# A change to a kernel

A Trainium2 kernel in Tile. Each change is traced through the code before it is run; then its result is given, and at the end why.

## The inputs

From the reference program:

~~~python
D_MODEL = 1024
BATCH = 1
SEQ = 512
DEPTH = 2
N_MIXERS = 2
RMS_EPS = 1e-6
ROPE_THETA = 10000.0
Q_BLOCK = 128
MAX_POS_OFFSET = 4096
DA_HEADS = 8
DA_QK_DIM = 64
DA_V_DIM = 2 * DA_QK_DIM
DA_WIDTH = DA_HEADS * DA_V_DIM
MLA_HEADS = 8
MLA_Q_LORA = 384
MLA_KV_LORA = 256
MLA_NOPE = 128
MLA_ROPE = 64
MLA_V = 128
MLA_WIDTH = MLA_HEADS * MLA_V
MLA_IN = MLA_Q_LORA + MLA_KV_LORA + MLA_ROPE + MLA_WIDTH
DEPTH_2 = 1
D_MIX = D_MODEL
HEAD_DIM = 64
D_ATTN = D_MIX // 2
N_HEADS = D_ATTN // HEAD_DIM
D_CONV = D_MIX - D_ATTN
D_IN = 3 * D_ATTN + 2 * D_CONV
CONV_WIDTH = 31
DILATED_BRANCHES = ((128, 1), (512, 4), (2048, 16))
ATTN_BLOCK = 128
N_GROUPS = 4
EXPERTS_PER_GROUP = 8
N_EXPERTS = N_GROUPS * EXPERTS_PER_GROUP
TOP_K_INNER = 2
D_EXPERT = D_MODEL // 2
MOE_BLOCK = 256
NORM_EPS = 1e-6
N_MOD = 6
_drawn_inputs = setup_inputs
def setup_inputs(seed=0):
    out = dict(first_inputs(seed))
    for name, value in second_inputs(seed + 1).items():
        if name != "x":
            out[name + "_2"] = value
    return out
def setup_inputs(seed=0):
    import zlib
    import numpy as np
    out = dict(_drawn_inputs(seed))
    spreads = {}
    factors = {'norm_g0': 4.371,
     'lam_q1': 4.156,
     'lam_k1': 5.876,
     'lam_q2': 8.0,
     'lam_k2': 8.0,
     'subln_g': 5.071,
     'ada_b1': 3.972,
     'norm_g1': 7.307,
     'q_a_norm_g': 8.0,
     'kv_a_norm_g': 6.588,
     'b_mod_2': 4.143,
     'g_norm1_2': 8.0,
     'conv_b_2': 8.0,
     'conv_ln_g_2': 8.0,
     'conv_ln_b_2': 8.0,
     'g_norm2_2': 4.768,
     'b_router_group_2': 5.712,
     'b_router_expert_2': 8.0}
    for name, (base, spread) in spreads.items():
        noise = np.random.default_rng([zlib.crc32(name.encode()), seed]).standard_normal(out[name].shape)
        drawn = base * np.exp(spread * noise) if base else spread * noise
        out[name] = __import__('jax').numpy.asarray(drawn.astype(out[name].dtype))
    for name, factor in factors.items():
        out[name] = (out[name] * factor).astype(out[name].dtype)
    return out
~~~

## The kernel

This version passes the check below. Parts that the changes do not touch are left out, as marked.

~~~python
import math
from contextlib import ExitStack
import numpy as np
import concourse.bass as bass
import concourse.tile as tile
from concourse import mybir
from concourse._compat import with_exitstack
from concourse.masks import make_identity
F32 = mybir.dt.float32
F32R = mybir.dt.float32r
I32 = mybir.dt.int32
AF = mybir.ActivationFunctionType
# ... lines 13 to 15 left out
P = 128
D = 1024
S = 512
KT = D // P
TT = S // P
# ... lines 21 to 33 left out
def packed_constants():
# ... lines 35 to 46 left out
    for j in range(2):
        for i in range(TT):
            k[:, K_AID + 4 * j + i] = j * S + i * P + np.arange(P) + 1
    half = 32
    inv = np.power(10000.0, -np.arange(half) / half).astype(np.float32)
    k[:, K_INV] = np.tile(inv, 4)
    for i in range(8):
        k[np.arange(P), K_DIAG + i * P + np.arange(P)] = -8.0 * 2.0 ** -(i + 1)
    return k
class Block:
    def __init__(self, ctx, tc, I, out):
        self.tc, self.nc, self.I, self.out = tc, tc.nc, I, out
        self.const = ctx.enter_context(tc.tile_pool(name="const", bufs=1))
        self.ps = ctx.enter_context(tc.tile_pool(name="ps", bufs=1, space=PSUM))
        self.dram = ctx.enter_context(tc.tile_pool(name="dram", bufs=1, space=bass.MemoryType.DRAM))
        self.later = []
# ... lines 63 to 69 stand in the diff
        self.win = [mybir.EngineType.Activation, mybir.EngineType.DVE]
    def bank(self, tag, bufs):
        return self.ps.tile([P, 512], F32, tag=tag, bufs=bufs, name="ps_" + tag)
    def mm(self):
        return self.bank("mm", 4)
    def sc(self):
        return self.bank("sc", 2)
    def tp(self):
        return self.bank("tp", 1)
    def pv(self):
        return self.bank("pv", 1)
    def ring(self):
        self.nring += 1
        more = self.wr2 is not None and self.nring % (self.nraw + 4) >= self.nraw
        pool, bufs = (self.wr2, 4) if more else (self.wr, self.nraw)
        return pool.tile([P, 1024], F32, tag="raw", name="raw", bufs=bufs)
    def load_raw(self, src):
        dims = list(src.shape[1:])
        raw = self.ring()
# ... lines 89 to 98 left out
    def split_w(self, raw, perm=None):
        nc = self.nc
        kt, n = raw.shape[1:]
        hi = self.wr.tile([P, 512], F32R, tag="hi", name="hi")[:, :kt * n].rearrange("p (k n) -> p k n", k=kt)
        lo = self.wr.tile([P, 512], F32R, tag="lo", name="lo")[:, :kt * n].rearrange("p (k n) -> p k n", k=kt)
        if perm is None:
            nc.scalar.copy(hi, raw)
            nc.gpsimd.tensor_tensor(lo, raw, hi, op=ALU.subtract)
        else:
            m, t, i = perm
            r = raw.rearrange("p k (m t i) -> p k m t i", m=m, t=t)
            for j in range(t):
                f = lambda x: x[:, :, j * m * i:(j + 1) * m * i].rearrange("p k (m i) -> p k m i", m=m)
                nc.scalar.copy(f(hi), r[:, :, :, j])
                nc.gpsimd.tensor_tensor(f(lo), r[:, :, :, j], f(hi), op=ALU.subtract)
        return hi, lo
    def weights(self, src, perm=None, seen=None):
        kt = src.shape[1]
        n = int(np.prod(src.shape[2:]))
        big, small = max(1, 1024 // n), max(1, 512 // n)
        for k0 in range(0, kt, big):
            kb = min(big, kt - k0)
            raw = self.load_raw(src[:, k0:k0 + kb])
            for k1 in range(0, kb, small):
# ... lines 123 to 125 left out
                hi, lo = self.split_w(raw[:, k1:k1 + kn, :], perm)
                yield k0 + k1, kn, hi, lo
    def proj_f(self, tiles, src, rhs, perm=None, seen=None):
        nc = self.nc
        kt = src.shape[1]
        w = int(np.prod(src.shape[2:])) // len(tiles)
        for k0, kn, hi, lo in self.weights(src, perm, seen):
            for i, t in enumerate(tiles):
                for k in range(kn):
                    rh, rl = rhs(k0 + k)
                    wh, wl = hi[:, k, i * w:(i + 1) * w], lo[:, k, i * w:(i + 1) * w]
                    first, last = k0 + k == 0, k0 + k == kt - 1
# ... lines 138 to 141 left out
    def scaled(self, pool, A):
        nc = self.nc
        hh = pool.tile([P, KT, S], F32R, tag="hh", name="xh")
        hl = pool.tile([P, KT, S], F32R, tag="hl", name="xl")
# ... lines 146 to 150 left out
    def proj_x(self, src, rhs, B):
# ... lines 152 to 160 left out
        self.drain(self.proj_f(t, src, rhs, seen=seen))
# ... lines 162 to 164 left out
    def proj_t(self, tiles, src, lhs):
        nc = self.nc
        kt = src.shape[1]
        for t in tiles:
            nc.tensor.matmul(t, self.zrow[:, 0:P], self.zrow, start=True, stop=True)
        for k0, kn, hi, lo in self.weights(src):
            for tt in range(TT):
                o = tiles[tt // 2][:, (tt % 2) * 256:(tt % 2) * 256 + 256]
                for k in range(kn):
                    xh, xl = lhs(k0 + k)
                    xh, xl = xh[:, tt * P:(tt + 1) * P], xl[:, tt * P:(tt + 1) * P]
                    wh, wl = hi[:, k, :], lo[:, k, :]
# ... lines 177 to 180 left out
    def acc_t(self, tiles, wts, kt, lhs):
        nc = self.nc
        for tt in range(TT):
            o = tiles[tt // 2][:, (tt % 2) * 256:(tt % 2) * 256 + 256]
            for k in range(kt):
                xh, xl = lhs(k)
                xh, xl = xh[:, tt * P:(tt + 1) * P], xl[:, tt * P:(tt + 1) * P]
                wh, wl = wts(k)
# ... lines 189 to 192 left out
    def split_x(self, hi, lo, src, lo_eng=None):
        nc = self.nc
        nc.scalar.copy(hi, src)
        (lo_eng or nc.vector).tensor_tensor(lo, src, hi, op=ALU.subtract)
    def split_p(self, hi, lo, src, parts=None):
# ... lines 198 to 202 left out
    def setup(self):
        nc, I, const = self.nc, self.I, self.const
        self.ident = const.tile([P, P], F32, name="ident")
# ... lines 206 to 214 left out
        self.silu = [const.tile([P, KT], F32, name=f"silu{i}") for i in range(2)]
        def columns(pool, names, dma, name):
            rows = []
            prow = pool.tile([P, P], F32, name=name)
            at = 0
# ... lines 220 to 321 left out
    def square(self, acc, t, scale=1.0, tag="acc0", bufs=1, add=None, sq=None):
# ... lines 323 to 330 left out
        (add or nc.vector).tensor_tensor(acc, acc, sq, op=ALU.add)
# ... lines 332 to 334 left out
        for i, acc in enumerate(accs):
# ... lines 336 to 341 left out
    def rstd(self, acc, n, eps=EPS, sums=None):
        V = self.nc.vector
# ... lines 344 to 354 left out
        for tt in range(TT):
# ... lines 356 to 359 left out
        V = self.nc.vector
# ... lines 361 to 366 left out
        for _ in range(3):
# ... lines 368 to 371 left out
    def make_h(self, pool, src, rstd, A, B):
        h, steps = self.h_steps(pool, src, rstd, A, B)
        self.drain(steps)
        return h
    def h_steps(self, pool, src, rstd, A, B):
        nc = self.nc
        hh = pool.tile([P, KT, S], F32R, tag="hh", name="hh")
        hl = pool.tile([P, KT, S], F32R, tag="hl", name="hl")
        def steps():
# ... lines 381 to 388 left out
    def rope(self, a, b, rows, pool, twice=False):
# ... lines 390 to 400 left out
        hl = pool.tile([P, 3, 1024], F32R, tag="rhl", name="rhl", bufs=1)
# ... lines 402 to 417 left out
        for kt in range(nk):
# ... lines 419 to 421 left out
    def residual(self, parts, src, gate, x, done=None, early=False, last=None):
        nc = self.nc
        def product(t, w, rhs, ks, start, stop):
            for f2 in range(2):
                for k in ks:
                    rh, rl = rhs(k)
                    wh, wl = (a[:, k, f2 * P:(f2 + 1) * P] for a in w)
                    nc.tensor.matmul(t[f2], wh, rh, start=start and k == ks[0], stop=False)
                    nc.tensor.matmul(t[f2], wh, rl, start=False, stop=False)
                    nc.tensor.matmul(t[f2], wl, rh, start=False, stop=stop and k == ks[-1])
# ... lines 432 to 445 left out
        for half in range(2):
# ... lines 447 to 471 left out
        I = self.I
# ... lines 473 to 480 left out
    def drain(*gens):
        for g in gens:
            for _ in g:
                pass
# ... lines 485 to 498 left out
        while name not in self.mods:
# ... lines 500 to 502 left out
        for _ in range(n):
# ... lines 504 to 512 left out
        for _ in steps:
# ... lines 514 to 527 left out
    def layer0(self):
        nc, tc, I = self.nc, self.tc, self.I
        w = I["w_in0"].rearrange("(k p) f -> p k f", p=P)
        with tc.tile_pool(name="da", bufs=1) as pl, tc.tile_pool(name="dar", bufs=2) as pr:
            units = [{} for _ in range(4)]
            h = self.first_unit(units[0], w, pl, pr)
            with tc.tile_pool(name="sp", bufs=1, side="right") as self.sp:
                self.drain(self.more)
# ... lines 536 to 545 left out
            A = self.affine(self.col["norm_g1"], self.mod("ada1")[:, 8:16], "A1")
# ... lines 547 to 552 left out
        self.acc = [None] if scale is None else [None, None]
# ... lines 554 to 567 left out
    def x_norm(self, out):
        self.drain(out)
# ... lines 570 to 574 left out
        self.rx = self.tmp.tile([P, 512], F32, tag="on", name="rx", bufs=1)
# ... lines 576 to 589 left out
    def da_rope(self, U, part, t, pr):
        hl = self.rope(t[0], t[1], P, pr, twice=(part == 1))
# ... lines 592 to 601 left out
    def first_unit(self, U, w, pl, pr):
        nc, I = self.nc, self.I
        V = nc.vector
        ada = self.const.tile([P, 16], F32, name="ada0")
        A = self.const.tile([P, KT], F32, name="A0")
# ... lines 607 to 609 left out
        h, steps = self.h_steps(pl, self.xT, self.rstd0, A, ada)
# ... lines 611 to 615 left out
        rows = {}
# ... lines 617 to 650 left out
        for j in range(4):
# ... lines 652 to 657 left out
            for part in range(2):
                hi, lo = self.split_w(rqk[:, :, 256 * part:256 * part + 256], (4, 2, 32))
                for i in range(2):
                    for k in range(2):
                        rh, rl = h(2 * j + k)
                        wh, wl = hi[:, k, i * P:(i + 1) * P], lo[:, k, i * P:(i + 1) * P]
                        t, first, last = qk[part][i], j + k == 0, 2 * j + k == KT - 1
# ... lines 665 to 667 left out
            hi, lo = self.split_w(rv[:, j % 2 * 2:j % 2 * 2 + 2, :])
            for tt in range(TT):
                o = vt[tt // 2][:, (tt % 2) * 256:(tt % 2) * 256 + 256]
                for k in range(2):
                    xh, xl = (x[:, tt * P:(tt + 1) * P] for x in h(2 * j + k))
                    wh, wl = hi[:, k, :], lo[:, k, :]
# ... lines 674 to 693 left out
        for kt in range(4):
# ... lines 695 to 698 left out
    def da_att(self, U, u, pl, pr):
# ... lines 700 to 732 left out
        def finish(i):
# ... lines 734 to 743 left out
            if qt == 3:
                o = out["o"]
                on = self.tmp.tile([P, 512], F32, tag="on", name="on", bufs=1)
                acc = self.square(None, o, tag="acc1")
                y = []
                def norm():
                    y.append(self.rstd(acc, 128, sums=sums[hd]))
                    self.drain(U["z"])
                    nc.vector.scalar_tensor_tensor(on, o, self.subg, U["zs"][:, hd, :], op0=ALU.mult, op1=ALU.mult)
                def gated():
                    nc.vector.tensor_tensor(on, on, self.rspread(y[0]), op=ALU.mult)
                    self.split_x(oh[:, hd, :], ol[:, hd, :], on)
# ... lines 756 to 764 left out
    def layer1(self):
        nc, tc, I = self.nc, self.tc, self.I
        w = I["w_in1"].rearrange("(k p) f -> p k f", p=P)
        self.phase = 1
        with tc.tile_pool(name="la", bufs=1) as pl:
# ... lines 770 to 775 left out
            rr = rope.enter_context(tc.tile_pool(name="lrope", bufs=2, side="right"))
            with tc.tile_pool(name="lraw", bufs=1) as pr:
                for name, c0, n, g in (("c", 384, 2, "kv_a_norm_g"), ("q", 0, 3, "q_a_norm_g")):
# ... lines 779 to 786 left out
                    for i in range(0, n if name == "q" else 0, 2):
                        m = min(2, n - i)
                        t = [self.mm() for _ in range(m)]
                        self.drain(self.proj_f(t, w[:, :, c0 + i * P:c0 + (i + m) * P], h))
# ... lines 791 to 794 left out
                    if name == "q":
                        t = self.mm()
                        self.drain(self.proj_f([t], w[:, :, 640:704], h))
# ... lines 798 to 809 left out
                    if name == "q":
# ... lines 811 to 813 left out
                        self.drain(units[0]["z"])
                    lat[name] = lambda k, lh=lh, ll=ll: (lh[:, k, :], ll[:, k, :])
            with ExitStack() as st:
                prs = [st.enter_context(tc.tile_pool(name="lar0", bufs=1))]
                for g in range(2):
                    a, b = self.mm(), self.mm()
                    self.drain(self.proj_f([a, b], wq[:, :, 4 * g:4 * g + 4, 128:192], lat["q"], perm=(4, 2, 32)))
                    hl = self.rope(a, b, P, rr)
                    for m in range(4):
                        self.move_q(qps[:, 4 * g + m, :], hl[32 * m:32 * m + 32])
                self.drain(self.la_proj(units[0], 0, lat, pl, prs[0]))
                self.pull_mods(2)
                rope.close()
                prs.append(st.enter_context(tc.tile_pool(name="lar1", bufs=1)))
# ... lines 828 to 838 left out
                self.drain(self.la_out(units[3], 3, self.x_done(None, self.col["final_norm_g"], prs[0])))
    def la_proj(self, U, hp, lat, pl, pr):
        nc, I = self.nc, self.I
# ... lines 842 to 870 left out
    def la_att(self, U, hp, kps, pl, pr):
# ... lines 872 to 898 left out
        def finish(i):
# ... lines 900 to 909 left out
            if qt == 3:
                self.drain(U["z"])
                on = self.tmp.tile([P, 512], F32, tag="on", name="on", bufs=1)
# ... lines 913 to 917 left out
    def block2(self):
        nc, tc, I = self.nc, self.tc, self.I
        w = I["w_in_2"][0].rearrange("(k p) f -> p k f", p=P)
        wo = I["w_out_2"][0]
        V = nc.vector
# ... lines 923 to 930 left out
        rx = self.tmp.tile([P, 512], F32, tag="on", name="rx", bufs=1)
        nc.scalar.copy(rx, self.rspread(y12))
        A = self.affine(self.col["g_norm1_2"], self.mod("mod0")[:, 8:16], "A2")
        V.tensor_tensor(A, A, g, op=ALU.mult)
        hp = self.hp
        with tc.tile_pool(name="dl", bufs=1) as pl, tc.tile_pool(name="dlr", bufs=2) as pr:
# ... lines 937 to 957 left out
            self.drain(self.conv_in(0, y, w, h, pl, pr))
            for c in (1, 2, 3):
                self.mix(self.conv_in(c, y, w, h, pl, pr), 2.6)
                self.drain(conv[c - 1])
# ... lines 962 to 975 left out
            self.drain(conv)
# ... lines 977 to 980 left out
            parts = [(0, lambda k: (oh[:, k, :], ol[:, k, :]))]
# ... lines 982 to 1003 left out
        for _ in att:
# ... lines 1005 to 1034 left out
        acc = self.mm()
# ... lines 1036 to 1044 left out
        acc = self.mm()
# ... lines 1046 to 1058 left out
        yh = pl.tile([P, 8, 512], F32R, tag="hh", name="yh")
        yl = pl.tile([P, 8, 512], F32R, tag="hl", name="yl")
# ... lines 1061 to 1065 left out
            th = self.tmp.tile([P, 512], F32, tag="on", name="th", bufs=1)
# ... lines 1067 to 1080 left out
    def dl_qk(self, U, j, w, h, pl, pr):
# ... lines 1082 to 1084 left out
        for part in range(2):
            t = self.mm()
            yield from self.proj_f([t], w[:, :, part * 512 + j * P:part * 512 + j * P + P], h)
            hl = pr.tile([P, 3, 512], F32R, tag="dhl", name="dhl")
# ... lines 1089 to 1098 left out
    def dl_att(self, U, j, o_parts, pr, dist, cnt, diag):
# ... lines 1100 to 1125 left out
        def finish(i):
# ... lines 1127 to 1135 left out
            self.transpose_p(pp.pop(i), nk, ph[:, :nk, qc], pq[:, :nk, qc])
            if qt % 2:
                for kt in range(nk):
                    q0 = P if kt == qt else 0
                    oc = o[:, qt // 2 * 256 + q0:qt // 2 * 256 + 256]
                    a, b = vh[:, kt, :], vl[:, kt, :]
                    nc.tensor.matmul(oc, a, ph[:, kt, q0:], start=(kt == 0), stop=False)
                    nc.tensor.matmul(oc, a, pq[:, kt, q0:], start=False, stop=False)
                    nc.tensor.matmul(oc, b, ph[:, kt, q0:], start=False, stop=(kt == qt))
            if qt == 3:
                r = slice(64 * m, 64 * m + 64)
                self.split_x(oh[r], ol[r], o[r, :])
        yield from self.pipeline(8, score, soft, finish)
    def router_weights(self, pl):
        nc, I, const = self.nc, self.I, self.const
        self.A3 = self.affine(self.col["g_norm2_2"], self.mod("mod2")[:, 0:8], "A3")
        wr = pl.tile([P, 2, KT, 36], F32, name="wrt")
# ... lines 1153 to 1158 left out
        col = lambda c: c.unsqueeze(2).broadcast_to([P, KT, 36])
        nc.vector.tensor_tensor(wb, w, col(self.mod("mod1")[:, 8:16]), op=ALU.mult)
        nc.vector.tensor_tensor(w, w, col(self.A3), op=ALU.mult)
        t = self.tp()
        for k in range(KT):
            nc.tensor.matmul(t[:, 0:36], self.ones[1], wb[:, k, :], start=(k == 0), stop=(k == KT - 1))
        nc.vector.tensor_tensor(self.lb, self.lb, t[:, 0:36], op=ALU.add)
        self.lw = w
    def logits(self, k):
        nc = self.nc
        if k == 0:
            self.lg = self.sc()
            nc.tensor.matmul(self.lg, self.zrow[:, 0:P], self.zrow, start=True, stop=True)
        for tt in range(TT):
            nc.tensor.matmul(self.lg[:, tt * 36:tt * 36 + 36], self.xT[:, k, tt * P:(tt + 1) * P], self.lw[:, k, :],
                             start=False, stop=(k == KT - 1), skip_group_check=True)
    def route(self, pl, rp):
        nc, const = self.nc, self.const
        V = nc.vector
# ... lines 1178 to 1192 stand in the diff
            n[0] += 1
            return pool.tile(shape, F32, name=f"r{n[0]}")
        def bc(a, shape):
            return a.broadcast_to(shape)
        T3 = [P, TT, 32]
        L = new([P, TT, 36], pl)
        V.tensor_tensor(L, self.lg[:, :TT * 36].rearrange("p (t f) -> p t f", t=TT), bc(y.unsqueeze(2), [P, TT, 36]),
                        op=ALU.mult)
        V.tensor_tensor(L, L, bc(self.lb.unsqueeze(1), [P, TT, 36]), op=ALU.add)
        G, E = L[:, :, 0:4], L[:, :, 4:36]
        def first_max(src, w, oh):
            m, b, eq = new([P, TT], pl), new([P, TT], pl), new([P, TT, w])
# ... lines 1205 to 1211 left out
        gm, _ = first_max(G, 4, og)
        off = new([P, TT, 4])
        V.tensor_scalar(off, og, 1.0, HUGE, op0=ALU.subtract, op1=ALU.mult)
# ... lines 1215 to 1231 left out
        pp = self.sc()
# ... lines 1233 to 1238 left out
        V.reduce_sum(rk, t4, axis=AX.X)
        V.tensor_scalar(rb, rk, 63.5, 1.0 / 128.0, op0=ALU.subtract, op1=ALU.mult)
        V.tensor_scalar(rb, rb, MAGIC, None, op0=ALU.add)
        V.tensor_scalar(rb, rb, MAGIC, None, op0=ALU.subtract)
# ... lines 1243 to 1258 left out
    def slots_of(self, rp, bc, K, R):
        nc, V = self.nc, self.nc.vector
        G, gm, m, b, oh, C, ls, rk = (R[x] for x in ("G", "gm", "m", "b", "oh", "C", "ls", "rk"))
        n = [0]
        def new(shape):
            n[0] += 1
            return rp.tile(shape, F32, name=f"s{n[0]}")
# ... lines 1266 to 1269 left out
        V.tensor_tensor(gd, G, bc(gm.unsqueeze(2), [P, TT, 4]), op=ALU.subtract)
        nc.scalar.activation(gd, gd, AF.Exp)
        V.reduce_sum(pg, gd, axis=AX.X)
        V.reciprocal(pg, pg)
        e2 = new([P, TT])
        V.tensor_tensor(e2, m[1], m[0], op=ALU.subtract)
        nc.scalar.activation(e2, e2, AF.Exp)
        r = new([P, TT])
        V.tensor_scalar(r, e2, 1.0, None, op0=ALU.add)
# ... lines 1279 to 1315 left out
        V.tensor_tensor(b7, i7, bc(end.unsqueeze(1), [1, 7, 32]), op=ALU.is_lt)
        V.tensor_tensor(a7, a7, b7, op=ALU.mult)
# ... lines 1318 to 1320 left out
        V.tensor_scalar(b7, i7, 128.0, 128.0, op0=ALU.mult, op1=ALU.add)
        V.tensor_tensor(b7, b7, bc(s32.unsqueeze(1), [1, 7, 32]), op=ALU.add)
        V.tensor_tensor(b7, b7, a7, op=ALU.mult)
# ... lines 1324 to 1338 left out
        pos, ov, an, sl, blk = (new([P, 2, TT]) for _ in range(5))
        V.tensor_tensor(pos, rk, st, op=ALU.subtract)
        tiles_over(ov, pos, [P, 2, TT])
        V.scalar_tensor_tensor(sl, ov, -128.0, pos, op0=ALU.mult, op1=ALU.add)
        V.tensor_scalar(an, ov, 0.0, None, op0=ALU.is_gt)
        V.tensor_tensor(bs, bs, ov, op=ALU.add)
        V.tensor_tensor(bs, bs, eid, op=ALU.subtract)
        V.scalar_tensor_tensor(bs, bs, 31.0, an, op0=ALU.add, op1=ALU.mult)
        V.tensor_tensor(blk, eid, bs, op=ALU.add)
        tb = self.sc()
        for j in range(2):
            os_ = rp.tile([P, TT, P], F32, tag="os", name="os", bufs=1)
            V.tensor_tensor(os_, bc(K(K_IOTA, 128).unsqueeze(1), [P, TT, P]), bc(sl[:, j, :].unsqueeze(2), [P, TT, P]),
                            op=ALU.is_equal)
            obk = rp.tile([P, TT, 40], F32, tag="obk", name="obk", bufs=1)
            V.tensor_tensor(obk, bc(K(K_IOTA, 40).unsqueeze(1), [P, TT, 40]),
                            bc(blk[:, j, :].unsqueeze(2), [P, TT, 40]), op=ALU.is_equal)
            vals = rp.tile([P, TT, 2, 40], F32, tag="vals", name="vals", bufs=1)
# ... lines 1357 to 1361 left out
        V.tensor_copy(self.slot_w, tb[:, 40:80])
        em_ = new([P, 40])
        V.tensor_scalar(em_, tb[:, 0:40], 0.0, 65536.0, op0=ALU.is_equal, op1=ALU.mult)
        V.scalar_tensor_tensor(self.slots, tb[:, 0:40], -1.0, em_, op0=ALU.add, op1=ALU.add)
    def h2_rows(self, y):
        nc = self.nc
        rp = self.right.enter_context(self.tc.tile_pool(name="rt0", bufs=1, side="right"))
        dg = rp.tile([P, KT, P], F32, name="dga")
        for k in range(KT):
            nc.scalar.activation(dg[:, k, :], self.ident, AF.Copy, scale=self.A3[:, k:k + 1])
        brow = rp.tile([P, D], F32, name="brow")
        self.row(brow, self.mod("mod1")[:, 8:16])
        for tt in range(TT):
            ht = rp.tile([P, D], F32, tag="htok", name="htok", bufs=4)
            for f in range(2):
                t = self.mm()
                for k in range(4):
                    nc.tensor.matmul(t[:, k * P:(k + 1) * P], self.xT[:, 4 * f + k, tt * P:(tt + 1) * P],
                                     dg[:, 4 * f + k, :], start=True, stop=True)
                fs = slice(f * 512, f * 512 + 512)
                if f and tt < 2:
                    nc.vector.scalar_tensor_tensor(ht[:, fs], t, y[:, tt:tt + 1], brow[:, fs], op0=ALU.mult, op1=ALU.add)
                else:
# ... lines 1385 to 1398 stand in the diff
        plan = [(0, c) for c in ("g0", "u0", "g1", "u1")]
        for e in range(32):
            nxt = [] if e == 31 else [(e + 1, c) for c in ("g0", "u0", "g1", "u1")]
            if e == 30:
                plan += nxt + [(e, "d0"), (e, "d1")]
            else:
                plan += nxt[0:2] + [(e, "d0")] + nxt[2:3] + [(e, "d1")] + nxt[3:4]
        with tc.tile_pool(name="moe", bufs=1) as pl, ExitStack() as st:
            self.mraw = [st.enter_context(tc.tile_pool(name="mraw", bufs=1))]
            self.loaded, self.split = {}, {}
            def stream():
# ... lines 1410 to 1412 left out
            self.loads = stream()
            next(out)
            for _ in range(self.npre):
                next(self.loads)
            self.drain(out)
# ... lines 1418 to 1423 left out
            self.gt2 = pl.tile([P, D], F32, name="gt2")
            self.mhl = st.enter_context(tc.tile_pool(name="mhl", bufs=self.nmhl))
            with tc.tile_pool(name="rt", bufs=1) as rp:
                rest = self.route(pl, rp)
                self.split = {(0, "g0"): list(self.halves(0, "g0"))}
                for _ in range(self.nmraw[0] - self.npre):
                    next(self.loads)
                self.right.close()
            pr = st.enter_context(tc.tile_pool(name="moeh", bufs=1, side="right"))
            hs = pr.tile([P, KT, 2 * S + P], F32, name="hs", bufs=1)
            self.mraw.append(st.enter_context(tc.tile_pool(name="mraw2", bufs=1)))
            with tc.tile_pool(name="moer", bufs=2) as pr:
                self.mr, self.late = pr, {}
                rows = self.sort_rows(hs, pl, pr)
                next(rows)
                nc.gpsimd.memset(hs[:, :, 2 * S:], 0.0)
                cur = self.gate_up(0, hs[:, :, 0:P], pr)
                with tc.tile_pool(name="rl", bufs=1, side="right") as rp:
                    rest(rp)
                for _ in cur[0]:
# ... lines 1444 to 1477 stand in the diff
        raw = self.raw_tile(self.nload % sum(self.nmraw) >= self.nmraw[0])
# ... lines 1479 to 1485 stand in the diff
        hi = self.mhl.tile([P, 1024], F32R, tag="hi", name="mhi")
        lo = self.mhl.tile([P, 1024], F32R, tag="lo", name="mlo")
        hi = hi.rearrange("p (k n) -> p k n", k=raw.shape[1])
        lo = lo.rearrange("p (k n) -> p k n", k=raw.shape[1])
        nc.scalar.copy(hi, raw)
        nc.vector.tensor_tensor(lo, raw, hi, op=ALU.subtract)
        return hi, lo
    def chunk(self, e, c):
        while (e, c) not in self.loaded:
            next(self.loads)
        return self.loaded.pop((e, c))
    def sort_rows(self, hs, pl, pr):
        nc = self.nc
        def gather(b, gx):
            nc.gpsimd.indirect_dma_start(out=gx, out_offset=None, in_=self.h2d[:, :],
                                         in_offset=bass.IndirectOffsetOnAxis(ap=self.order[:, b:b + 1], axis=0),
                                         bounds_check=S - 1, oob_is_err=False)
        def turn(b, gx):
# ... lines 1504 to 1511 stand in the diff
        gx = {}
        def get(b):
            if b < 2 or b > 5:
                gx[b] = pl.tile([P, D], F32, tag="y", name="gx", bufs=2)
            elif b < 4:
                gx[b] = raw[:, b % 2 * D:b % 2 * D + D]
            else:
                g = pr.tile([P, KT, P], F32R, tag=("gh", "gl")[b % 2], name="gx")
                gx[b] = g.rearrange("p k s -> p (k s)").bitcast(F32)
            gather(b, gx[b])
        raw = self.raw_tile(1)
        for b in range(6):
            get(b)
        for b in range(8):
            turn(b, gx.pop(b))
            if b < 2:
                get(b + 6)
            yield
    def halves(self, e, c):
        if (e, c) in self.split:
            yield from self.split.pop((e, c))
        elif e == "v":
# ... lines 1534 to 1542 stand in the diff
            k = raw.shape[1] // 2
            for half in range(2):
                yield self.split_m(raw[:, k * half:k * half + k, :])
    def gate_up(self, e, win, pr):
        nc = self.nc
        gh = pr.tile([P, KT, P], F32R, tag="gh", name="gh")
        gl = pr.tile([P, KT, P], F32R, tag="gl", name="gl")
        self.split_x(gh, gl, win)
        acc = [self.mm(), self.mm()]
        def steps():
            for c in ("g0", "u0", "g1", "u1"):
                a = acc[c[0] == "u"]
                for half, (hi, lo) in enumerate(self.halves(e, c)):
                    for k in range(2):
                        kt = 4 * int(c[1]) + 2 * half + k
                        nc.tensor.matmul(a, gh[:, kt, :], hi[:, k, :], start=(kt == 0), stop=False)
                        nc.tensor.matmul(a, gl[:, kt, :], hi[:, k, :], start=False, stop=False)
                        nc.tensor.matmul(a, gh[:, kt, :], lo[:, k, :], start=False, stop=(kt == KT - 1))
                    yield
        return steps(), acc
    def hidden(self, acc, sw, pr):
        hid = pr.tile([P, 512], F32, tag="hid", name="hid", bufs=1)
        self.nc.scalar.activation(hid, acc[0], AF.Silu)
        self.nc.vector.scalar_tensor_tensor(hid, hid, sw, acc[1], op0=ALU.mult, op1=ALU.mult)
        return hid
    def hidden_t(self, hid, pr, tags=("hdh", "hdl"), n=4):
# ... lines 1569 to 1575 stand in the diff
    def down(self, e, h, slot, pr):
        nc = self.nc
        hh, hl = h
        acc = [self.sc(), self.sc()]
        for c in ("d0", "d1"):
            for k, (hi, lo) in enumerate(self.halves(e, c)):
                kt = 2 * int(c[1]) + k
                for f in range(2):
                    wh, wl = hi[:, 0, f * 512:f * 512 + 512], lo[:, 0, f * 512:f * 512 + 512]
                    nc.tensor.matmul(acc[f], hh[:, kt, :], wh, start=(kt == 0), stop=False)
# ... lines 1586 to 1591 stand in the diff
            if e == 31:
                self.add_sums(0)
            yh, yl = (self.mr.tile([P, KT, P], F32R, tag=t, name=t).rearrange("p k s -> p (k s)") for t in ("gh", "gl"))
            for f, fs in enumerate(halves):
                nc.vector.tensor_tensor(y[:, fs], acc[f], self.gt2[:, fs], op=ALU.mult)
                self.split_x(yh[:, fs], yl[:, fs], y[:, fs])
            self.late[e] = yh, yl
            if e == 31:
                self.add_sums(1)
# ... lines 1601 to 1607 stand in the diff
    def row(self, dst, col):
        nc = self.nc
        for half in range(2):
            t = self.mm()
            for k in range(4):
                c = 4 * half + k
                nc.tensor.matmul(t[:, k * P:(k + 1) * P], col[:, c:c + 1].broadcast_to([P, P]), self.ident,
                                 start=True, stop=True)
            nc.scalar.copy(dst[:, half * 512:half * 512 + 512], t)
    def overflow(self, hs, pl, pr):
        nc, tc, I = self.nc, self.tc, self.I
        cur = pl.tile([P, 2, 8], F32, name="ovcur")
        nc.vector.tensor_copy(cur[:, 0, :], self.slots[:, 32:40])
        nc.vector.tensor_copy(cur[:, 1, :], self.slot_w[:, 32:40])
        own = pl.tile([1, 2, 8], I32, name="ovown")
        nc.vector.tensor_copy(own[:, 0, :], self.ov_e)
        nc.vector.tensor_copy(own[:, 1, :], self.starts[:, 32:40])
        nxt = pl.tile([P, 2, 8], F32, name="ovnxt")
        nown = pl.tile([1, 2, 8], I32, name="ovnown")
        it = pl.tile([P, 1], I32, name="ovit")
        total = nc.values_load(self.ov_e[0:1, 7:8], min_val=0, max_val=7)
        with tc.For_i(0, total, 1):
            e = nc.sync.value_load(own[0:1, 0, 0:1], min_val=0, max_val=31)
            r = nc.values_load(own[0:1, 1, 0:1], engines=self.win, min_val=0, max_val=2 * S)
            nc.vector.tensor_copy(it, cur[:, 0, 0:1])
            self.ov_w = {n: I[w][0, bass.ds(e, 1)][0] for n, w in
                         (("g", "w_exp_gate_2"), ("u", "w_exp_up_2"), ("d", "w_exp_down_2"))}
            steps, acc = self.gate_up("v", hs[:, :, bass.ds(r, P)], pr)
            self.drain(steps)
            hh = self.hidden_t(self.hidden(acc, cur[:, 1, 0:1], pr), pr)
            self.drain(self.down("v", hh, it, pl))
            nc.vector.tensor_copy(nxt[:, :, 0:7], cur[:, :, 1:8])
            nc.vector.tensor_copy(cur[:, :, 0:7], nxt[:, :, 0:7])
# ... lines 1641 to 1656 stand in the diff
    def final(self, pl):
        nc = self.nc
        V = nc.vector
        halves = [slice(f * 512, f * 512 + 512) for f in range(2)]
        ss = pl.tile([P, TT, 2], F32, name="fss")
        banks = [self.mm, self.mm, self.mm, self.mm, self.tp, self.pv, self.sc, self.sc]
        total = []
# ... lines 1664 to 1670 stand in the diff
                for i, y in enumerate(self.late[e]):
                    nc.tensor.matmul(total[2 * tt + f], self.to_tok[e][:, tt, :], y[:, fs], start=False,
                                     stop=(e == LATE[-1] and i == 1))
        def squares(tt):
            for f, fs in enumerate(halves):
                nc.scalar.activation(self.ys[tt][:, 1, fs], total[2 * tt + f], AF.Square, accum_out=ss[:, tt, f:f + 1])
        def finish(t0):
            v = pl.tile([P, 2], F32, name=f"fv{t0}")
            V.tensor_tensor(v, ss[:, t0:t0 + 2, 0], ss[:, t0:t0 + 2, 1], op=ALU.add)
            V.tensor_scalar(v, v, 1.0 / D, EPS, op0=ALU.mult, op1=ALU.add)
            r = self.rsqrt(v, 2, f"f{t0}", pl)
            for tt in (t0, t0 + 1):
                for f, fs in enumerate(halves):
                    o = self.ys[tt][:, 0, fs]
                    V.scalar_tensor_tensor(o, total[2 * tt + f], r[:, tt - t0:tt - t0 + 1], self.gfin[:, fs],
                                           op0=ALU.mult, op1=ALU.mult)
                    nc.sync.dma_start(self.out[0, tt * P:(tt + 1) * P, fs], o)
        begin(0)
        rows(0, LATE[0])
        rows(0, LATE[1])
# ... lines 1691 to 1693 left out
        rows(1, LATE[0])
        rows(1, LATE[1])
        squares(1)
        begin(2)
        rows(2, LATE[0])
        rows(2, LATE[1])
# ... lines 1700 to 1703 left out
        rows(3, LATE[0])
        rows(3, LATE[1])
        squares(3)
        finish(2)
    def token_map(self, pl):
        nc, V = self.nc, self.nc.vector
        self.to_tok = {}
        z = pl.tile([P, D], F32, tag="y", name="zero", bufs=2)
        nc.gpsimd.memset(z, 0.0)
        iota = self.kc[:, K_IOTA - K_TRI:K_IOTA - K_TRI + P]
        for e in LATE:
            s = pl.tile([P, 2], F32, name=f"tm{e}")
            V.tensor_copy(s[:, 0:1], self.slots[:, e:e + 1])
            V.tensor_scalar(s[:, 1:2], s[:, 0:1], float(S), -float(S), op0=ALU.is_ge, op1=ALU.mult)
# ... lines 1718 to 1725 left out
    def run(self):
        tc = self.tc
        self.right = ExitStack()
        with self.right, tc.tile_pool(name="tiny", bufs=4) as self.tiny:
            xp = self.right.enter_context(tc.tile_pool(name="xt", bufs=1, side="right"))
            self.tmp = self.right.enter_context(tc.tile_pool(name="tmp", bufs=2, side="right"))
            self.xT = xp.tile([P, KT, S], F32, name="xT")
            self.md = self.right.enter_context(tc.tile_pool(name="md", bufs=1, side="right"))
            with ExitStack() as self.right2:
                self.experts(self.dense())
    def start(self):
        nc, I = self.nc, self.I
# ... lines 1738 to 1740 left out
        for tt in range(TT):
# ... lines 1742 to 1748 left out
        for tt in range(TT):
            for f in range(2):
                fs = slice(f * 512, f * 512 + 512)
# ... lines 1752 to 1761 left out
        self.rstd0 = self.tmp.tile([P, 512], F32, tag="on", name="rstd0", bufs=1)
        nc.vector.tensor_copy(self.rstd0, r)
    def dense(self):
# ... lines 1765 to 1767 left out
        with tc.tile_pool(name="rope", bufs=1) as self.rp, tc.tile_pool(name="wr", bufs=3) as self.wr:
            with tc.tile_pool(name="wr2", bufs=1) as self.wr2:
                with tc.tile_pool(name="sp", bufs=1, side="right") as self.sp:
# ... lines 1771 to 1789 left out
    arrays, I = {}, {}
# ... lines 1791 to 1793 left out
        I[name] = nc.dram_tensor(f"in_{name}_dram", a.shape, mybir.dt.from_np(a.dtype), kind="ExternalInput").ap()
# ... lines 1795 to 1802 left out
~~~

## The check

Each version is built for the chip and then run in the instruction-level simulator with its race detector on. The run must end, and the outputs must be finite and agree with the reference within bounds. A version can fail by a data race, a semaphore race, a deadlock, NaN or inf, wrong values, a read of memory that it has not written, or a refusal by the build. The simulator fills memory that was never written with NaN and refuses most reads of bytes that still belong to an earlier tile. Tile gives a tile its slot at its first write; tiles of one tag take their slots in the order in which the code first writes them, while other ready work may be reordered; a deadlock over slots is found when the kernel is built.

## Change 1, to the kernel above

~~~diff
--- before.py
+++ after.py
@@ -63,7 +63,7 @@
         self.phase = 0
         self.wr2, self.nring = None, 0
         self.mods = {}
-        self.nmraw, self.npre, self.nmhl, self.nload = (8, 1), 7, 3, 0
+        self.nmraw, self.npre, self.nmhl, self.nload = (8, 1), 7, 4, 0
         self.p0, self.m0, self.r0 = (4.0, 5.0, 4.8, 1.2), (1.3, 0.7, 0.9, 0.31), (0.35, 0.25, 0.2, 0.0)
         self.p1, self.m1, self.r1 = (2.8, 3.2, 5.8, 2.2), (0.9, 1.2, 1.3, 0.8), (0.35, 0.4, 0.35, 0.02)
         self.p2, self.m2 = (3.2, 1.8, 1.6, 0.0), (1.0, 1.1)
@@ -1178,15 +1178,15 @@
         K = lambda a, n: self.kc[:, a - K_TRI:a - K_TRI + n]
         self.h2d = self.dram.tile([S, D], F32, name="h2d")
         self.yd = self.dram.tile([2 * S, D], F32, name="yd")
-        self.xtok = pl.tile([P, TT, D], F32, name="xtok")
+        self.xd = self.dram.tile([S, D], F32, name="xd")
         self.order = const.tile([P, 8], I32, name="order")
         self.starts = const.tile([1, 40], I32, name="starts")
         self.slots = const.tile([P, 40], I32, name="slots")
         self.slot_w = const.tile([P, 40], F32, name="slotw")
         self.ov_e = const.tile([1, 8], I32, name="ove")
         y = self.y3
-        self.h2_rows(y)
-        self.x_rows()
+        rp0 = self.h2_rows(y)
+        self.x_rows(rp0)
         self.row(self.gt2, self.mod("mod2")[:, 8:16])
         n = [0]
         def new(shape, pool=rp):
@@ -1385,14 +1385,17 @@
                     nc.scalar.activation(ht[:, fs], t, AF.Copy, scale=y[:, tt:tt + 1])
                     nc.gpsimd.tensor_tensor(ht[:, fs], ht[:, fs], brow[:, fs], op=ALU.add)
             nc.sync.dma_start(self.h2d[tt * P:(tt + 1) * P, :], ht)
-    def x_rows(self):
+        return rp
+    def x_rows(self, rp):
         nc = self.nc
         for tt in range(TT):
+            xt = rp.tile([P, D], F32, tag="htok", name="xtok", bufs=4)
             for half in range(2):
                 t = self.mm()
                 for k in range(4):
                     nc.tensor.transpose(t[:, k * P:(k + 1) * P], self.xT[:, 4 * half + k, tt * P:(tt + 1) * P], self.ident)
-                nc.scalar.copy(self.xtok[:, tt, half * 512:half * 512 + 512], t)
+                nc.scalar.copy(xt[:, half * 512:half * 512 + 512], t)
+            nc.sync.dma_start(self.xd[tt * P:(tt + 1) * P, :], xt)
     def experts(self, out):
         nc, tc, I = self.nc, self.tc, self.I
         names = {"g": "w_exp_gate_2", "u": "w_exp_up_2", "d": "w_exp_down_2"}
@@ -1444,34 +1447,119 @@
                     next(rows, None)
                 self.drain(rows)
                 self.token_map(pl)
-                for e in range(32):
-                    if e == 6:
-                        for _ in range(3):
-                            next(self.loads)
-                        self.overflow(hs, pl, pr)
-                    if e == 31:
-                        self.drain(self.loads)
-                        self.load_sums()
-                    hid = self.hidden(cur[1], self.slot_w[:, e:e + 1], pr) if e < 31 else None
-                    nxt = None
-                    if e < 31:
-                        r = nc.values_load(self.starts[0:1, e + 1:e + 2], engines=self.win, min_val=0, max_val=2 * S)
-                        nxt = self.gate_up(e + 1, hs[:, :, bass.ds(r, P)], pr)
-                    more = iter(nxt[0] if nxt else ())
-                    next(more, None)
-                    next(more, None)
-                    hh = self.hidden_t(hid, pr) if e < 31 else last
-                    next(more, None)
-                    next(more, None)
-                    if e == 30:
-                        self.drain(more)
-                        last = self.hidden_t(self.hidden(nxt[1], self.slot_w[:, 31:32], pr), pr, ("gh", "gl"), KT)
-                    for _ in self.down(e, hh, self.slots[:, e:e + 1], pl):
-                        next(more, None)
-                    self.drain(more)
-                    cur = nxt
+                self.stream_experts(cur[1], hs, pl, pr)
                 self.final(pl)
             st.close()
+    def pin(self):
+        bb = self.nc.cur_bb
+        if self.pinned[0] is not bb:
+            self.pinned = [bb, len(bb.bb.instructions), {}]
+            return
+        _, at, last = self.pinned
+        traced = bb.bb.instructions
+        for ins in traced[at:]:
+            if ins.engine in (mybir.EngineType.PE, mybir.EngineType.Activation, mybir.EngineType.DVE):
+                if ins.engine in last:
+                    self.tc.add_manual_dep(ins, last[ins.engine].name, mybir.DependencyInfo(
+                        mybir.DependencyClass.NoSync, mybir.DependencyReason.DATA), reason="program order")
+                last[ins.engine] = ins
+        self.pinned[1] = len(traced)
+    def stream_experts(self, acc, hs, pl, pr):
+        nc = self.nc
+        self.pinned = [None, 0, {}]
+        rows, accs, hid, hdt, dacc = {}, {0: acc}, {}, {}, {}
+        chunks = {"g": ("g0", "u0", "g1", "u1"), "d": ("d0", "d1")}
+        def window(e):
+            r = nc.values_load(self.starts[0:1, e:e + 1], engines=self.win, min_val=0, max_val=2 * S)
+            gh = pr.tile([P, KT, P], F32R, tag="gh", name="gh")
+            gl = pr.tile([P, KT, P], F32R, tag="gl", name="gl")
+            self.split_x(gh, gl, hs[:, :, bass.ds(r, P)])
+            rows[e] = gh, gl
+        def silu(e):
+            hid[e] = pr.tile([P, 512], F32, tag="hid", name="hid", bufs=1)
+            nc.scalar.activation(hid[e], accs[e][0], AF.Silu)
+        def gated(e):
+            if e not in hid:
+                silu(e)
+            nc.vector.scalar_tensor_tensor(hid[e], hid[e], self.slot_w[:, e:e + 1], accs.pop(e)[1], op0=ALU.mult,
+                                           op1=ALU.mult)
+        def turn(e):
+            t = hdt[e] = self.tp()
+            for k in range(4):
+                nc.tensor.transpose(t[:, k * P:(k + 1) * P], hid[e].rearrange("t (p k) -> t k p", k=4)[:, k, :],
+                                    self.ident)
+        def parts(e):
+            tags, n = (("gh", "gl"), KT) if e == 31 else (("hdh", "hdl"), 4)
+            hh, hl = (pr.tile([P, n, P], F32R, tag=t, name=t, bufs=2 if n == KT else 1)[:, 0:4, :] for t in tags)
+            self.split_x(hh, hl, hdt[e].rearrange("p (k s) -> p k s", k=4))
+            hdt[e] = hh, hl
+        def step(kind, e, j):
+            def mms(hi, lo):
+                if kind == "g":
+                    if j == 0:
+                        accs[e] = [self.mm(), self.mm()]
+                    gh, gl = rows[e]
+                    a = accs[e][chunks["g"][j // 2][0] == "u"]
+                    for k in range(2):
+                        kt = 4 * (j // 4) + 2 * (j % 2) + k
+                        nc.tensor.matmul(a, gh[:, kt, :], hi[:, k, :], start=(kt == 0), stop=False)
+                        nc.tensor.matmul(a, gl[:, kt, :], hi[:, k, :], start=False, stop=False)
+                        nc.tensor.matmul(a, gh[:, kt, :], lo[:, k, :], start=False, stop=(kt == KT - 1))
+                else:
+                    if j == 0:
+                        dacc[e] = [self.sc(), self.sc()]
+                    hh, hl = hdt[e]
+                    for f in range(2):
+                        wh, wl = hi[:, 0, f * 512:f * 512 + 512], lo[:, 0, f * 512:f * 512 + 512]
+                        nc.tensor.matmul(dacc[e][f], hh[:, j, :], wh, start=(j == 0), stop=False)
+                        nc.tensor.matmul(dacc[e][f], hl[:, j, :], wh, start=False, stop=False)
+                        nc.tensor.matmul(dacc[e][f], hh[:, j, :], wl, start=False, stop=(j == 3))
+            return (e, chunks[kind][j // 2], j % 2), mms
+        def run(prog):
+            steps = [x[0] for x in prog if not callable(x)]
+            made, taken, at = [], {}, 0
+            for x in prog:
+                if callable(x):
+                    x()
+                else:
+                    while at < len(steps) and at < steps.index(x[0]) + self.nmhl:
+                        e, c, half = steps[at]
+                        if half == 0:
+                            taken[e, c] = self.chunk(e, c)
+                        raw = taken.pop((e, c)) if half else taken[e, c]
+                        k = raw.shape[1] // 2
+                        made.append(self.split_m(raw[:, k * half:k * half + k, :]))
+                        del raw
+                        at += 1
+                        self.pin()
+                    x[1](*made.pop(0))
+                self.pin()
+        def period(e):
+            g = lambda j: step("g", e + 1, j)
+            d = lambda j: step("d", e, j)
+            prog = [lambda: gated(e), g(0), g(1), lambda: turn(e), g(2), lambda: parts(e), g(3)]
+            if e < 30:
+                prog += [d(0), g(4), lambda: window(e + 2), d(1), g(5), lambda: silu(e + 1), d(2), g(6), d(3),
+                         lambda: self.product(e, dacc.pop(e), pl), g(7)]
+                return prog
+            f = lambda j: step("d", 31, j)
+            return prog + [g(4), g(5), lambda: silu(31), g(6), g(7), self.load_sums, d(0), lambda: gated(31), d(1), lambda: turn(31), d(2),
+                           lambda: parts(31), d(3), f(0), self.load_x, lambda: self.product(30, dacc.pop(30), pl), f(1), f(2), f(3),
+                           lambda: self.product(31, dacc.pop(31), pl)]
+        window(1)
+        prog = []
+        for e in range(6):
+            prog += period(e)
+        run(prog)
+        for _ in range(3):
+            next(self.loads)
+        self.overflow(hs, pl, pr)
+        self.pinned = [None, 0, {}]
+        prog = []
+        for e in range(6, 30):
+            prog += period(e)
+        prog += period(30)
+        run(prog)
     def raw_tile(self, i):
         return self.mraw[i].tile([P, 2048], F32, tag="raw", name="mraw", bufs=self.nmraw[i])
     def load_m(self, w, c):
@@ -1479,7 +1567,7 @@
         self.nload += 1
         k, i = (2, int(c[1])) if c[0] == "d" else (4, int(c[1]))
         raw = raw.rearrange("p (k n) -> p k n", k=k)
-        self.nc.sync.dma_start(raw, w[i * k * P:(i + 1) * k * P, :].rearrange("(k p) f -> p k f", p=P))
+        self.nc.sync.dma_start(raw, w.rearrange("(p k) f -> p k f", p=P)[:, i * k:(i + 1) * k, :])
         return raw
     def split_m(self, raw):
         nc = self.nc
@@ -1504,8 +1592,8 @@
             for half in range(2):
                 t = self.tp() if half else self.pv()
                 for k in range(4):
-                    nc.tensor.transpose(t[:, k * P:(k + 1) * P], gx[:, (4 * half + k) * P:(4 * half + k + 1) * P],
-                                        self.ident)
+                    nc.tensor.transpose(t[:, k * P:(k + 1) * P],
+                                        gx.rearrange("t (p k) -> t k p", k=KT)[:, 4 * half + k, :], self.ident)
                 dst = hs[:, 4 * half:4 * half + 4, b * P:(b + 1) * P]
                 tv = t.rearrange("p (k s) -> p k s", k=4)
                 (nc.scalar.copy if half else nc.vector.tensor_copy)(dst, tv)
@@ -1534,9 +1622,9 @@
             for half in range(2):
                 raw = self.mhl.tile([P, 1024], F32R, tag="hi", name="vraw").bitcast(F32)
                 k = 1 if c[0] == "d" else 2
-                r = (2 * int(c[1]) + half) * k * P
+                r = (2 * int(c[1]) + half) * k
                 raw = raw.rearrange("p (k n) -> p k n", k=k)
-                self.nc.sync.dma_start(raw, self.ov_w[c[0]][r:r + k * P, :].rearrange("(k p) f -> p k f", p=P))
+                self.nc.sync.dma_start(raw, self.ov_w[c[0]].rearrange("(p k) f -> p k f", p=P)[:, r:r + k, :])
                 yield self.split_m(raw)
         else:
             raw = self.chunk(e, c)
@@ -1569,7 +1657,7 @@
         nc = self.nc
         t = self.tp()
         for k in range(4):
-            nc.tensor.transpose(t[:, k * P:(k + 1) * P], hid[:, k * P:(k + 1) * P], self.ident)
+            nc.tensor.transpose(t[:, k * P:(k + 1) * P], hid.rearrange("t (p k) -> t k p", k=4)[:, k, :], self.ident)
         hh, hl = (pr.tile([P, n, P], F32R, tag=t, name=t, bufs=2 if n == KT else 1)[:, 0:4, :] for t in tags)
         self.split_x(hh, hl, t.rearrange("p (k s) -> p k s", k=4))
         return hh, hl
@@ -1586,6 +1674,9 @@
                     nc.tensor.matmul(acc[f], hl[:, kt, :], wh, start=False, stop=False)
                     nc.tensor.matmul(acc[f], hh[:, kt, :], wl, start=False, stop=(kt == 3))
                 yield
+        self.product(e, acc, pr, slot)
+    def product(self, e, acc, pr, slot=None):
+        nc = self.nc
         y = pr.tile([P, D], F32, tag="y", name="y", bufs=2)
         halves = [slice(f * 512, f * 512 + 512) for f in range(2)]
         if e in LATE:
@@ -1601,7 +1692,7 @@
             return
         for f, fs in enumerate(halves):
             nc.scalar.copy(y[:, fs], acc[f])
-        self.scatter(slot, y)
+        self.scatter(self.slots[:, e:e + 1] if slot is None else slot, y)
     def scatter(self, slot, y):
         self.nc.gpsimd.indirect_dma_start(out=self.yd[:, :], out_offset=bass.IndirectOffsetOnAxis(ap=slot, axis=0),
                                           in_=y, in_offset=None, bounds_check=2 * S - 1, oob_is_err=False)
@@ -1641,16 +1732,23 @@
             nc.vector.tensor_copy(nown[:, :, 0:7], own[:, :, 1:8])
             nc.vector.tensor_copy(own[:, :, 0:7], nown[:, :, 0:7])
     def load_sums(self):
+        self.drain(self.loads)
         self.ys = []
         for tt in range(TT):
             y = self.raw_tile(0).rearrange("p (j f) -> p j f", j=2)
             for j in range(2):
                 self.nc.sync.dma_start(y[:, j], self.yd[j * S + tt * P:j * S + (tt + 1) * P, :])
             self.ys.append(y)
+    def load_x(self):
+        self.xtok = []
+        for t in (0, 2):
+            x = self.raw_tile(0).rearrange("p (j f) -> p j f", j=2)
+            self.nc.sync.dma_start(x, self.xd[t * P:(t + 2) * P, :].rearrange("(j p) f -> p j f", p=P))
+            self.xtok += [x[:, 0], x[:, 1]]
         self.gfin = self.raw_tile(0)[:, 0:D]
         self.nc.sync.dma_start(self.gfin, self.I["g_final_2"].unsqueeze(0).broadcast_to([P, D]))
     def add_sums(self, tt):
-        V, y, x = self.nc.vector, self.ys[tt], self.xtok[:, tt, :]
+        V, y, x = self.nc.vector, self.ys[tt], self.xtok[tt]
         V.tensor_tensor(y[:, 0], y[:, 0], y[:, 1], op=ALU.add)
         V.tensor_tensor(y[:, 0], y[:, 0], self.gt2, op=ALU.mult)
         V.tensor_tensor(x, x, y[:, 0], op=ALU.add)
@@ -1664,7 +1762,7 @@
         def begin(tt):
             for fs in halves:
                 t = banks.pop(0)()
-                nc.tensor.matmul(t, self.ident, self.xtok[:, tt, fs], start=True, stop=False)
+                nc.tensor.matmul(t, self.ident, self.xtok[tt][:, fs], start=True, stop=False)
                 total.append(t)
         def rows(tt, e):
             for f, fs in enumerate(halves):
~~~

### Trace

1. The diff, in order.
- `nmhl` 3 to 4: one more [P,1024] F32R slot for each of `hi` and `lo` in `mhl`.
- `xtok` leaves pool `pl`; a DRAM tile `xd` [512,1024] is added.
- `h2_rows` returns its pool; `x_rows` writes `htok` tiles there and sends them to `xd`.
- The expert loop becomes `stream_experts`, with `pin`, `window`, `silu`, `gated`, `turn`, `parts`, `step`, `run` and `period`. Tags touched: `gh`, `gl`, `hid`, `hdh`, `hdl`, `hi`, `lo`, `raw`, `y`; banks `mm`, `sc`, `tp`.
- `load_m`, the `"v"` branch of `halves`, `turn` in `sort_rows` and `hidden_t` change from `(k p)` to `(p k)`.
- `product` is split out of `down`; `load_sums` drains the loads; `load_x` fetches x and `gfin`; `add_sums` and `final` index a list.

2. Space. `mhl` grows by 2 x 4096 = 8192 bytes per partition. `xtok` gave back 4 x 1024 x 4 = 16384 bytes. The net is 8192 bytes less, and `htok` reuses its four existing slots, so no growth remains to sum.

3. `x_rows`. Does `xt` overwrite a `htok` tile whose store to `h2d` is in flight? There are four `h2_rows` tiles and four `xtok` tiles in `bufs=4`; each new tile takes a slot released after its DMA reader, a dependency that Tile tracks. Both halves of `xt` are written by `nc.scalar.copy(xt[:, half * 512:...], t)` before the store. The pool lives until `self.right.close()`, which comes after `self.route(pl, rp)`. `load_x` reads `xd` rows t*128 to (t+2)*128 for t = 0 and 2, all 512 written.

4. Layout. Are weights and activations permuted alike? Gate and up: row index is p*8+kt, with `[:, i*4:(i+1)*4, :]` for i = 0, 1; `gx.rearrange("t (p k) -> t k p", k=KT)[:, 4*half+k, :]` puts the same p*8+kt on partition p. Down: 512 rows as p*4+k, two at a time, against `hid.rearrange("t (p k) -> t k p", k=4)`. The overflow branch uses `r = (2*int(c[1])+half)*k`, with k = 2 or 1, reaching 0 to 6 or 0 to 3 in the same view. The contraction is the same set in another order.

5. Load order. Does consumption follow the plan? For e = 0 the plan gives (1,g0),(1,u0),(0,d0),(1,g1),(0,d1),(1,u1). `period(0)` first uses g(0), g(2), d(0), g(4), d(2), g(6): the same order. For e = 30 the plan gives four chunks of 31, then (30,d0),(30,d1), then (31,d0),(31,d1), and `period(30)` agrees.

6. Raw slots at the end. There are 4 + 180 + 6 + 2 = 192 chunks. The last eight in pool 0 are numbers 183 to 187, 189, 190, 191 (188 % 9 = 8 goes to pool 1). `load_sums` takes the slots of 183 to 186 and `load_x` those of 187, 189 and 190. At f(0) the lookahead of four has split f(0) to f(3), so 190 is already read when `load_x` is traced. Seven tiles fit eight slots.

7. `gh`/`gl`, two slots. `window(e+2)` in `period(e)` needs the slot of window e, whose last matmul was g(7) in `period(e-1)`. At the end of `period(5)` window 7 is live and window 6 is finished; `gate_up("v", ...)` in `overflow` takes the slot of window 6. The end case, `parts(31)`, then `product(30)` and `product(31)`, takes slots of windows 30, 31 and of `parts(31)`, each after its last reader.

8. `hid`, one slot: `hid[e] = pr.tile([P, 512], F32, tag="hid", name="hid", bufs=1)`. Within periods, does silu(e+1) meet a live hid[e]? hid[e]'s last reader is `turn(e)`, placed after g(1), while `silu(e+1)` comes after g(5). That is fine inside a run.

9. Now the break between the runs. The first program is `for e in range(6): prog += period(e)`. `period(5)` has e < 30 and so contains `lambda: silu(e + 1)`, that is silu(6): hid[6] is created and first written by the Silu activation, through the same `pr`. Its readers are `gated(6)`, which finds `e in hid` and reads and writes it, and `turn(6)`. Both belong to `period(6)`, in the second program.

10. Between them stands `self.overflow(hs, pl, pr)`. Its loop body calls `self.hidden(acc, cur[:, 1, 0:1], pr)`, and `hidden` does `pr.tile([P, 512], F32, tag="hid", name="hid", bufs=1)` and writes it by an activation. Is this another pool or another tag? `stream_experts(cur[1], hs, pl, pr)` receives the `moer` pool, and passes the same `pr` on; the tag is `hid` and the count is 1 in both. So the loop's tile needs the slot that hid[6] holds.

11. Can hid[6] be released earlier, or the reads be moved ahead? The release of a tile depends on all its accessors, and gated(6) and turn(6) are among them. Both are traced after the `with tc.For_i(0, total, 1)` block, and `turn(6)` first writes a `tp` tile that follows, in tag order, the `tp` tile of the loop body's `hidden_t`, so `turn(6)` comes after the loop in the instruction stream. The loop body's activation cannot be placed before the slot is free, and the slot is freed only by instructions behind the loop. `total` may be 0 at run time, but the body is scheduled at build all the same, so the data do not matter. The cycle is closed.

12. Did the removed loop have this? There `if e == 6:` called `overflow` before `hid = self.hidden(cur[1], ...)` of expert 6, and hid of expert 5 had been read by `hidden_t`. Only the accumulators were live across the loop. The new early `silu` carries a hid tile across it.

13. Other tiles across the loop. accs[6] holds two of the four `mm` banks, and `gate_up("v")` takes the other two. `made` is empty when `run` returns, because lookahead stops at `len(steps)`, so `hi` and `lo` are free. hdt[5] was read by d(3), so `hdh`, `hdl` and `tp` are free. Of all these tags, only `hid` is blocked.

14. `pin` adds NoSync edges from each PE, Activation and DVE instruction to its predecessor on that engine, and restarts on a new block through `self.pinned[0] is not bb`. It gives the loop no way past step 11. Whether `LATE` is (30, 31) lies in left-out lines, and nothing rests on it.

15. Weighing. The layout, raw ring and space hold by steps 2 to 7. The single `hid` slot is held by silu(6) through the overflow loop that needs it, on every schedule and regardless of inputs. The expectation is that scheduling cannot finish and the build reports a deadlock over the slot, before any simulated value exists.

Verdict before the run: it deadlocks (chance of passing: 5 in 100).

### Result

The version deadlocked.

~~~text
DeadlockException: Deadlock detected!
Tile hid_11156 (needed by I-11021, BassTileLoopBlock from kernel.py::1720) is waiting for a slot of tag 'hid' (without tag= or offset=, a tile's tag is its name) of pool 'moer' (bufs=1); all of that tag's slots are held by hid_10956.
Tile mraw_11437 (needed by I-11438, InstDMACopy from kernel.py::1570) is waiting for a slot of tag 'raw' of pool 'mraw' (bufs=8); all of that tag's slots are held by mraw_10992, mraw_10994, mraw_10996, mraw_11268, mraw_11333, mraw_11367, mraw_11395, mraw_11420.
Tile mraw_11564 (needed by I-11565, InstDMACopy from kernel.py::1570) is waiting for a slot of tag 'raw' of pool 'mraw2' (bufs=1); all of that tag's slots are held by mraw_11306.
If the tiles on a line above must be live at the same time, raise bufs= for their tag or give some of them another tag.
  line 1897, in kernel: with tile.TileContext(nc) as tc:
~~~

## Trying a fix

Steps 9 to 11 found it. `hid_10956` is the tile of `silu(6)`, `hid_11156` the one `hidden` needs in the overflow loop (I-11021); tag `hid` of `moer` has bufs=1. The eight `mraw` slots and `mraw_11306` are most likely stalled behind it.

~~~diff
--- before.py
+++ after.py
@@ -1540,5 +1540,5 @@
             prog = [lambda: gated(e), g(0), g(1), lambda: turn(e), g(2), lambda: parts(e), g(3)]
             if e < 30:
-                prog += [d(0), g(4), lambda: window(e + 2), d(1), g(5), lambda: silu(e + 1), d(2), g(6), d(3),
+                prog += [d(0), g(4), lambda: window(e + 2), d(1), g(5), lambda: None if e == 5 else silu(e + 1), d(2), g(6), d(3),
                          lambda: self.product(e, dacc.pop(e), pl), g(7)]
                 return prog
~~~

With no `silu(6)` before `overflow`, the last reader of the `hid` slot is `turn(5)`, so the loop's tile can take it; `gated(6)` then calls `silu(6)` itself, from `accs[6]`, which keeps two of four `mm` banks. No space is added. The remaining risk is a fault the deadlock hid: the pinned order, the raw slots of `load_sums` and `load_x`, or a race at the end. The counts of steps 6 and 7 argue against a slot shortage. Chance of passing: 84 in 100.

The patched version passed the check.

The pass confirms that keeping `silu(6)` out of `period(5)` removes the deadlock, and with it the waits for `raw` slots; the patched version was not run on a chip. The patch cures the fault for the check. It gives up the early Silu of expert 6 alone. A second slot, or a separate tag for the loop's tile, would also give that tile a slot, at 2048 bytes more per partition, but neither was run.

## Why change 1 failed

The deciding rule is that a tag's slot stays held until every accessor of its tile is done, and that a loop block is scheduled as a unit, with the accessors traced behind it that data or tag order tie to its body (here `turn(6)`, by tag `tp`) ordered after it, so it cannot wait for them. The slot half shows in the message's "all of that tag's slots are held by"; the code gives the count of one. Before the change `overflow` ran at `e == 6` ahead of `hid = self.hidden(...)`, so no `hid` tile crossed the loop.

On a chip. The build stops while the instructions are being ordered, so no program exists and nothing reaches a chip.

The trace in hindsight. Steps 9 to 11 decided it.

Step 12 is false in "Only the accumulators were live across the loop": the old code ran `next(self.loads)` three times just before `overflow`, so loaded raw tiles crossed it too. Its point about `hid` holds.

Step 14 says too much in "each": the first call of `pin` in a block only records `len(bb.bb.instructions)` and returns, so the instructions traced before that call, those of the first `gated` of each run among them, get no edge. The verdict does not rest on this.

The other counts recompute: 192 chunks, seven tiles for eight slots, 188 % 9 = 8. The end case of step 7 rests on `LATE`, whose value is left out, so step 14's "nothing rests on it" holds for the verdict only. The patched version settles the doubts on layout, raw ring and pinning for this check. The trace named no second fault, and the run showed none.

To carry over. When software pipelining moves a tile's first write ahead of a dynamic loop, list every tile live across that loop and compare its pool, tag and `bufs` with the tiles the loop body requests, even if the trip count may be zero.
